# A change to a kernel

A Trainium2 kernel in raw Bass. Each change is traced through the code before it is run; then its result is given, and at the end why.

## The inputs

From the reference program:

~~~python
D_MODEL = 2048
BATCH = 1
SEQ = 256
DEPTH = 2
N_MIXERS = 4
WIDTH = D_MODEL
EPS = 1e-6
CONV_WIDTH = 31
HG_HEAD_DIM = 128
HG_HEADS = WIDTH // HG_HEAD_DIM
HG_CHUNK = 64
DA_HEAD_DIM = 128
DA_HEADS = WIDTH // (2 * DA_HEAD_DIM)
DA_V_DIM = 2 * DA_HEAD_DIM
ROPE_THETA = 500000.0
ROPE_DIM = DA_HEAD_DIM // 4
Q_BLOCK = 128
FN_GROUPS = 8
FN_GROUP_DIM = WIDTH // FN_GROUPS
N_CONV = len(range(0, DEPTH, N_MIXERS))
N_HGRN = len(range(1, DEPTH, N_MIXERS))
N_DIFF = len(range(2, DEPTH, N_MIXERS))
N_FNET = len(range(3, DEPTH, N_MIXERS))
DEPTH_2 = 1
NUM_MIXERS = 2
ATT_HEAD_DIM = 64
ATT_Q_HEADS = D_MODEL // ATT_HEAD_DIM
ATT_KV_HEADS = ATT_Q_HEADS // 8
ATT_GROUP = ATT_Q_HEADS // ATT_KV_HEADS
WINDOW = 128
ATT_BLOCK = WINDOW
ROPE_THETA_2 = 10000.0
QKV_WIDTH = (ATT_Q_HEADS + 2 * ATT_KV_HEADS) * ATT_HEAD_DIM
SSM_D_INNER = 2 * D_MODEL
SSM_HEAD_DIM = 64
SSM_HEADS = SSM_D_INNER // SSM_HEAD_DIM
SSM_GROUPS = 8
SSM_HEADS_PER_GROUP = SSM_HEADS // SSM_GROUPS
def setup_inputs(seed=0):
    out = dict(first_inputs(seed))
    for name, value in second_inputs(seed + 1).items():
        if name != "x":
            out[name + "_2"] = value
    return out
def setup_inputs(seed=0):
    import zlib
    import numpy as np
    out = dict(_drawn_inputs(seed))
    spreads = {}
    factors = {'conv_norm': 3.629,
     'conv_dw_b': 2.884,
     'conv_ln_g': 4.503,
     'conv_ln_b': 5.29,
     'hgrn_o_norm': 5.939,
     'mixer_norm_2': 8.0,
     'ffn_norm_2': 6.002,
     'attn_q_norm_2': 8.0,
     'attn_k_norm_2': 8.0,
     'attn_sinks_2': 41.104}
    for name, (base, spread) in spreads.items():
        noise = np.random.default_rng([zlib.crc32(name.encode()), seed]).standard_normal(out[name].shape)
        drawn = base * np.exp(spread * noise) if base else spread * noise
        out[name] = jnp.asarray(drawn.astype(out[name].dtype))
    for name, factor in factors.items():
        out[name] = (out[name] * factor).astype(out[name].dtype)
    return out
~~~

## The kernel

This version passes the check below. Parts that the changes do not touch are left out, as marked.

~~~python
from contextlib import ExitStack
import numpy as np
import concourse.bass as bass
from concourse import mybir
F32 = mybir.dt.float32
F32R = mybir.dt.float32r
I32 = mybir.dt.int32
ACT = mybir.ActivationFunctionType
ALU = mybir.AluOpType
AX = mybir.AxisListType
P = 128
D = 2048
S = 256
TB = S // P
KT = D // P
GC = 512
CK = 2
CPG = KT // CK
SLOTS = 4
EPS = 1e-6
# ... lines 21 to 25 left out
HPG = GC // P
HD = 64
QH = D // HD
KVH = QH // 8
D_FF = 5632
FKT = D_FF // P
FJ = D_FF // GC
FCH = FKT // CK
# ... lines 34 to 39 stand in the diff
    def __init__(self, iters, per_iter, chunk0, pair0, uses0, chunks=CPG, lead=0):
        self.chunk0, self.pair0, self.uses0 = chunk0, pair0, uses0
        assert iters == 1 or per_iter % 2 == 0
        self.uses_per = [sum(self.pair(k) == p for k in range(per_iter)) for p in range(2)]
        head = [(k, c) for cs in (range(chunks - 4), (chunks - 4, chunks - 3), (chunks - 2, chunks - 1))
                for k in range(lead) for c in cs]
        self.seq = head + [(k, c) for k in range(lead, per_iter) for c in range(chunks)]
        self.last = {k: i for i, (k, c) in enumerate(self.seq) if c == chunks - 1}
        self.chunks = chunks
        self.chunk1 = chunk0 + iters * len(self.seq)
# ... lines 50 to 52 left out
    def base(self, j):
        return self.chunk0 + j * len(self.seq)
    def done(self, j, k):
        return self.base(j) + self.last[k] + 1
    def use(self, j, k):
        return self.uses0[self.pair(k)] + j * self.uses_per[self.pair(k)] + k // 2
    def end(self, k):
        return self.last[k] + 1
# ... lines 61 to 70 left out
def is_first(j):
    return isinstance(j, int) and j == 0
class Hooks(dict):
    def put(self, tick, step):
        self.setdefault(tick, []).append(step)
        return self
    def later(self, ticks):
        return Hooks({t - ticks: steps for t, steps in self.items() if t >= ticks})
    def with_(self, other):
        for t, steps in other.items():
            self.setdefault(t, []).extend(steps)
        return self
def build(nc, t, out):
    ph = phases()
    ctx = ExitStack()
    with ctx:
        def sb(stack, name, shape, dt=F32):
            return stack.enter_context(nc.sbuf_tensor(name, shape, dt))
        def sem(name):
            return ctx.enter_context(nc.semaphore(name))
        raw = sb(ctx, "raw", [P, SLOTS, CK, GC])
        w_hi = sb(ctx, "w_hi", [P, SLOTS, CK, GC], F32R)
        w_lo = sb(ctx, "w_lo", [P, SLOTS, CK, GC], F32R)
        x = sb(ctx, "x", [P, TB, D])
        h_hi = sb(ctx, "h_hi", [P, KT, S], F32R)
        h_lo = sb(ctx, "h_lo", [P, KT, S], F32R)
# ... lines 97 to 108 stand in the diff
        lmask = sb(mix, "lmask", [P, len(LEVELS), P], I32)
        wmask = sb(mix, "wmask", [P, 3 * P])
        inv_freq = sb(mix, "inv_freq", [P, HD // 2])
        onorm = sb(mix, "onorm", [P, P])
        qkn = sb(mix, "qkn", [P, 2, HD])
# ... lines 114 to 121 stand in the diff
        cy = sb(conv_s, "cy", [P, KT, S])
        szt = sb(conv_s, "szt", [P, KT, S])
        atok = sb(conv_s, "atok", [P, TB, GC])
        sg = sb(conv_s, "sg", [P, TB, GC])
        xT = szt
        ln_std = sb(conv_s, "ln_std", [P, S])
# ... lines 128 to 131 left out
        qtok = sb(hs, "qtok", [P, TB, GC])
        aftok = sb(hs, "aftok", [P, TB, GC])
        abtok = sb(hs, "abtok", [P, TB, GC])
        vtok = sb(hs, "vtok", [P, TB, GC])
        sz = sb(hs, "sz", [P, TB, GC])
        qT = sb(hs, "qT", [P, HPG, S])
        kf = sb(hs, "kf", [P, HPG, S])
        kb = sb(hs, "kb", [P, HPG, S])
        Bc = sb(hs, "Bc", [P, HPG, S])
        Xc = sb(hs, "Xc", [P, HPG, S])
        E = sb(hs, "E", [P, 2, 2, HPG, S])
        ST = sb(hs, "ST", [P, 2, HPG, 2, P])
# ... lines 144 to 163 left out
        mix.close()
        f_hi = sb(ctx, "f_hi", [P, FKT, S], F32R)
        f_lo = sb(ctx, "f_lo", [P, FKT, S], F32R)
        acc = ctx.enter_context(nc.psum_tensor("acc", [P, 2, TB, GC], F32))
        T = ctx.enter_context(nc.psum_tensor("T", [P, 4, 512], F32))
        T01 = T[:, 0:2, :]
        T23 = T[:, 2:4, :]
        raw_in = [sem(f"raw_in{s}") for s in range(SLOTS)]
        hi_ready, split_ready, chunk_used = sem("hi_ready"), sem("split_ready"), sem("chunk_used")
        pair_free = [sem("pair_free0"), sem("pair_free1")]
        small_in, table_in, x_in = sem("small_in"), sem("table_in"), [sem(f"x_in{k}") for k in range(4)]
        const_ready, feat_in, xT_in = sem("const_ready"), sem("feat_in"), [sem(f"xT_in{k}") for k in range(4)]
        lb_diff, lb_ready = sem("lb_diff"), sem("lb_ready")
        x_done = sem("x_done")
        n_sq, n_ms, n_std, n_rstd, n_T, n_hi, n_lo = (sem(f"norm_{s}") for s in ("sq", "ms", "std", "rstd", "T", "hi", "lo"))
# ... lines 179 to 186 stand in the diff
            sem(f"att_{s}") for s in ("cs", "ang", "ev", "sq", "ss", "std", "rope", "T", "cp"))
        a_s, a_sm, a_m, a_p, a_sink, a_pt, a_ptc, a_o, a_y, a_yT, a_hi, a_lo = (
            sem(f"att_{s}") for s in ("s", "sm", "m", "p", "sink", "pt", "ptc", "o", "y", "yT", "yhi", "ylo"))
        f_g, f_y, f_T, f_h, f_l = (sem(f"ffn_{s}") for s in ("g", "y", "T", "hi", "lo"))
        out_ready, out_done = sem("out_ready"), sem("out_done")
        def rounded(ap):
            return ap.bitcast(F32)
        def flat(ap):
            return ap.rearrange("p a b -> p (a b)")
        def group_columns(k):
            return slice(k * GC, (k + 1) * GC)
        def slots(base, i):
            return base + i, i % SLOTS, base * (16 // SLOTS) + 16 * (i // SLOTS + 1)
        block = ctx.enter_context(nc.Block())
        @block.sync
        def _(sp):
# ... lines 203 to 207 left out
            def stream(name, j, source, hooks=None):
                base = ph[name].base(j)
                for i, (k, c) in enumerate(ph[name].seq):
                    for f in (hooks or {}).get(i, ()):
                        f()
                    n, slot, _ = slots(base, i)
                    W, col = source(k)
                    if not (isinstance(n, int) and n < SLOTS):
                        sp.wait_ge(split_ready, n - SLOTS + 1)
                    sp.dma_start(raw[:, slot, :, :], W[c * CK * P:(c + 1) * CK * P, bass.ds(col, GC)]
                                 .rearrange("(k p) n -> p k n", p=P)).then_inc(raw_in[slot], 16)
            W = t["conv_w_in"][0]
            def ab(j):
                at = Hooks()
                if is_first(j):
                    for k in range(4):
                        at.put(k, lambda k=k: turned_in(k)).put(4 + k, lambda k=k: x_rows_in(k))
                stream("conv_ab", j, lambda k: (W, k * D + j * GC), at)
# ... lines 226 to 228 left out
            stream("conv_z", 0, lambda k: (W, 2 * D + k * GC))
            stream("conv_out", 0, lambda k: (t["conv_w_out"][0], k * GC))
            with sp.Fori(0, 4) as j:
                stream("hgrn", j, lambda k: (t["hgrn_w_in"][0], k * D + j * GC))
            stream("hgrn_z", 0, lambda k: (t["hgrn_w_in"][0], 4 * D + k * GC))
            stream("hgrn_out", 0, lambda k: (t["hgrn_w_out"][0], k * GC))
            stream("kv_q", 0, lambda k: (t["attn_w_qkv_2"][0], (k - 1) * GC if k else D))
            stream("att_out", 0, lambda k: (t["attn_w_o_2"][0], k * GC))
            with sp.Fori(0, FJ) as j:
                stream("gate_up", j, lambda k: (t[("ffn_w_gate_2", "ffn_w_up_2")[k]][0], j * GC))
            stream("down", 0, lambda k: (t["ffn_w_down_2"][0], k * GC))
            for k in range(4):
                sp.wait_ge(out_ready, k + 1)
                sp.dma_start(out.rearrange("a (b p) d -> p (a b) d", p=P)[:, :, group_columns(k)],
                             x[:, :, group_columns(k)]).then_inc(out_done, 16)
# ... lines 244 to 257 stand in the diff
                                        ALU.subtract).then_inc(split_ready, 1)
                if n >= 16 and n % 16 == 3 and n < 80:
                    v_out(n // 16 - 1)
        @block.tensor
        def _(pe):
            def transposes(dst, src, done):
                for q in range(4):
                    for tb in range(TB):
                        at = (q % 2) * S + tb * P
                        last = nc.tensor.transpose(dst[:, q // 2, at:at + P], src[:, tb, q * P:(q + 1) * P], ident[:, :])
                last.then_inc(done, 1)
            def stream(name, j, hi, lo, hooks=None, need=None):
                p = ph[name]
                base = p.base(j)
                for i, (k, c) in enumerate(p.seq):
                    n, slot, _ = slots(base, i)
                    if need is not None and k == 0:
                        need(c)
                    if c == 0 and not (isinstance(p.use(j, k), int) and p.use(j, k) == 0):
                        pe.wait_ge(pair_free[p.pair(k)], 2 * p.use(j, k))
                    pe.wait_ge(split_ready, n + 1)
                    for kk in range(CK):
                        for tb in range(TB):
                            kt = c * CK + kk
                            o, a = acc[:, p.pair(k), tb, :], slice(tb * P, (tb + 1) * P)
                            nc.tensor.matmul(o, hi[:, kt, a], w_hi[:, slot, kk, :], start=kt == 0, stop=False)
                            nc.tensor.matmul(o, hi[:, kt, a], w_lo[:, slot, kk, :], start=False, stop=False)
                            last = nc.tensor.matmul(o, lo[:, kt, a], w_hi[:, slot, kk, :], start=False,
                                                    stop=kt == p.chunks * CK - 1)
                    last.then_inc(chunk_used, 1)
                    for f in (hooks or {}).get(i, ()):
                        f()
# ... lines 290 to 327 left out
            def mean():
                for half in range(2):
                    pe.wait_ge(c_tap, 3 * GROUP_TAPS + (half + 1) * HALF_TAPS)
                    for kt in (range(14), range(14, KT))[half]:
                        last = nc.tensor.matmul(T[:, 2, 0:S], ones[:, :], cy[:, kt, :], start=kt == 0, stop=kt == KT - 1)
                last.then_inc(c_mean, 1)
            def variance():
                for q in range(4):
                    pe.wait_ge(c_sq, q + 1)
                    for i in range(4):
                        last = nc.tensor.matmul(T[:, 3, 0:S], ones[:, :],
                                                (atok, sg)[q % 2].rearrange("p a (b c) -> p (a b) c", c=S)[:, i, :],
                                                start=q == 0 and i == 0, stop=q == 3 and i == 3)
                    last.then_inc(c_var, 1)
            at = Hooks().put(5, lambda: v_turn(3))
            for k in range(3):
                at.put(8 * k + 12, lambda k=k: z_turn(k))
            stream("conv_z", 0, h_hi, h_lo, at)
            z_turn(3)
            mean()
            variance()
            stream("conv_out", 0, y_hi, y_lo, x_turns("conv_out", 1, (c_zc, 8)), lambda c: pe.wait_ge(c_lo, c // 2 + 1))
# ... lines 350 to 371 stand in the diff
                for h in range(HPG):
                    v = lambda s: vtok[:, s, h * P:(h + 1) * P]
                    for tb in range(TB):
                        o = T[:, tb, h * P:(h + 1) * P]
                        nc.tensor.matmul(o, ST[:, 1, h, tb, :], v(tb), start=True, stop=False)
# ... lines 377 to 385 stand in the diff
                    stream("hgrn", j, h_hi, h_lo, x_turns("conv_out", 1, None).later(32), normed(1))
                else:
                    stream("hgrn", j, h_hi, h_lo, process(j - 1))
            qaai(0)
            qaai(1)
# ... lines 391 to 403 left out
            def k_turn():
                pe.wait_ge(a_rp, 1)
                for h in range(KVH):
                    for tb in range(TB):
                        last = nc.tensor.transpose(T[:, h // 2, (h % 2) * S + tb * P:(h % 2) * S + tb * P + P],
                                                   kdup[:, tb, h, :, :].rearrange("p a b -> p (a b)"), ident[:, :])
                last.then_inc(a_T, 1)
# ... lines 411 to 427 left out
            def turn_p(g, i):
                for h in (2 * i, 2 * i + 1):
# ... lines 430 to 434 left out
                    for b in range(3):
                        last = nc.tensor.transpose(T[:, h % 2, b * P:(b + 1) * P], sm[:, h, b * P:(b + 1) * P], ident[:, :])
                    last.then_inc(a_pt, 1)
# ... lines 438 to 479 left out
        def _(act):
            A = nc.scalar.activation
# ... lines 482 to 493 left out
            def stream(name, j, hooks=None):
                base = ph[name].base(j)
                for i in range(len(ph[name].seq)):
                    n, slot, loads = slots(base, i)
                    act.wait_ge(raw_in[slot], loads)
                    if not (isinstance(n, int) and n < SLOTS):
                        act.wait_ge(chunk_used, n - SLOTS + 1)
                    A(w_hi[:, slot, :, :], raw[:, slot, :, :], ACT.Copy).then_inc(hi_ready, 1)
                    for f in (hooks or {}).get(i, ()):
                        f()
            def evacuate(name, j, k, norm, dst, func=ACT.Copy, done=None):
                act.wait_ge(n_rstd, norm + 1)
                act.wait_ge(chunk_used, ph[name].done(j, k))
                for tb in range(TB):
                    A(dst[:, tb, :], acc[:, ph[name].pair(k), tb, :], func, scale=rs[:, norm, tb:tb + 1]).then_inc(pair_free[ph[name].pair(k)], 1)
                nc.scalar.drain().then_inc(done, 1)
            def x_hi(s, k):
# ... lines 511 to 514 left out
                for q in range(4):
                    kt = 4 * k + q
                    src = xT[:, kt, :] if s == 0 else T[:, q // 2, (q % 2) * S:(q % 2 + 1) * S]
                    last = A(h_hi[:, kt, :], src, ACT.Copy, scale=feat[:, kt, R_NORM0 + s:R_NORM0 + s + 1])
                last.then_inc(n_hi, 1)
            def x_squares(s, k):
# ... lines 521 to 525 left out
                for tb in range(TB):
                    last = A(fg[:, tb, :], x[:, tb, group_columns(k)], ACT.Square, accum_out=ssq[:, tb, k:k + 1])
                last.then_inc(n_sq, 1)
            def x_std(s):
                act.wait_ge(n_ms, s + 1)
                A(rms[:, 1, :], rms[:, 0, :], ACT.Sqrt, scale=1.0 / D, bias=eps[:, 0:1]).then_inc(n_std, 1)
# ... lines 532 to 538 left out
            def bounds_out():
                act.wait_ge(lb_diff, 2)
                for d in range(2):
                    A(lbt[:, d, 1, :], lbt[:, d, 0, :], ACT.Sigmoid, scale=-1.0)
                    A(lbt[:, d, 0, :], lbt[:, d, 0, :], ACT.Sigmoid).then_inc(lb_ready, 1)
            def pad_copy(j):
                act.wait_ge(c_T, j + 1)
                for b in range(2):
                    A(vpad[:, bass.ds(4 * j + 2 * b, 2), PAD:PAD + S], T[:, b, :].rearrange("p (a b) -> p a b", a=2),
                      ACT.Copy).then_inc(c_pad, 1)
            def v_steps(j):
                return Hooks().put(2, lambda: b_out(j)).put(6, lambda: pad_copy(j))
            def a_out(j):
                if not is_first(j):
                    act.wait_ge(c_T, j)
                evacuate("conv_ab", j, 0, 0, atok, ACT.Copy, c_a)
            def b_out(j):
                evacuate("conv_ab", j, 1, 0, sg, ACT.Sigmoid, c_sg)
            def ab(j):
                at = Hooks()
                if is_first(j):
# ... lines 560 to 566 stand in the diff
            ab(0)
            ab(1)
            with act.Fori(2, 4) as j:
                ab(j)
            def z_out(k):
                if k:
                    act.wait_ge(c_zT, k)
                evacuate("conv_z", 0, k, 0, sg, ACT.Silu, c_z)
            def z_copy(k):
                act.wait_ge(c_zT, k + 1)
                for b in range(2):
                    A(szt[:, 4 * k + 2 * b:4 * k + 2 * b + 2, :].rearrange("p a b -> p (a b)"), T[:, b, :],
                      ACT.Copy).then_inc(c_zc, 1)
# ... lines 580 to 583 left out
            def layer_norm():
                z_out(3)
                z_copy(3)
                for q in range(4):
# ... lines 588 to 590 left out
                    A(flat((atok, sg)[q % 2]), flat(cy[:, 4 * q:4 * q + 4, :]), ACT.Square).then_inc(c_sq, 1)
                act.wait_ge(c_var, 4)
                A(ln_std[:, :], T[:, 3, 0:S], ACT.Sqrt, bias=eps[:, 0:1]).then_inc(c_std, 1)
# ... lines 594 to 596 left out
            def ln_act(q):
                act.wait_ge(c_n, q + 1)
                for kt in range(4 * q, 4 * q + 4):
                    last = A(cy[:, kt, :], cy[:, kt, :], ACT.Silu, scale=feat[:, kt, R_LNG:R_LNG + 1], bias=feat[:, kt, R_LNB:R_LNB + 1])
                last.then_inc(c_act, 1)
            def ln_hi(q):
                act.wait_ge(c_g, q + 1)
                A(y_hi[:, 4 * q:4 * q + 4, :], cy[:, 4 * q:4 * q + 4, :], ACT.Copy).then_inc(c_hi, 1)
            at = Hooks().put(3, layer_norm).put(4, lambda: ln_hi(1)).put(4, lambda: ln_act(2)).put(5, lambda: ln_hi(2))
            at.put(5, lambda: ln_act(3)).put(6, lambda: ln_hi(3))
            stream("conv_out", 0, at.with_(x_norm("conv_out", 1)))
            def raw_out(j, k, dst):
                if not is_first(j):
                    if k < 3:
                        act.wait_ge(g_T, 3 * (j - 1) + k + 1)
                    else:
                        act.wait_ge(g_av, j)
                evacuate("hgrn", j, k, 1, dst, ACT.Copy, g_raw)
            def q_copy(j):
                act.wait_ge(g_T, 3 * j + 1)
                if not is_first(j):
                    act.wait_ge(g_mm, 9 * j)
                A(flat(qT[:, :, :]), flat(T01), ACT.Copy).then_inc(g_act, 1)
            def gates(j, d):
                act.wait_ge(g_T, 3 * j + 2 + d)
                if not is_first(j):
                    act.wait_ge(g_on, j)
                s = Bc[:, :, :] if d == 0 else E[:, 1, 0, :, :]
# ... lines 625 to 643 stand in the diff
                A(flat(E[:, 1, 1, :, :]), flat(T01), ACT.Square).then_inc(g_o, 1)
            def o_std(j):
# ... lines 646 to 657 stand in the diff
                for k, dst in enumerate((qtok, aftok, abtok)):
                    at.put(8 * k + 10, lambda k=k, dst=dst: raw_out(j, k, dst))
                stream("hgrn", j, at)
            qaai(0)
            qaai(1)
            with act.Fori(2, 4) as j:
# ... lines 664 to 668 left out
            def hz_hi(k):
                act.wait_ge(g_yT, k + 1)
                for b in range(2):
                    A(flat(y_hi[:, 4 * k + 2 * b:4 * k + 2 * b + 2, :]), T[:, 2 + b, :], ACT.Copy).then_inc(g_hi, 1)
            at = Hooks().put(0, lambda: raw_out(3, 3, vtok)).with_(process(3))
# ... lines 674 to 676 left out
            def sines():
                act.wait_ge(a_ang, 1)
                A(cs[:, 0, :, :].rearrange("p a b -> p (a b)"), ang[:, 0, :, :].rearrange("p a b -> p (a b)"), ACT.Sin)
                A(cs[:, 1, :, :].rearrange("p a b -> p (a b)"), ang[:, 1, :, :].rearrange("p a b -> p (a b)"), ACT.Sin).then_inc(a_cs, 1)
            stream("hgrn_out", 0, at.later(32).with_(x_norm("hgrn_out", 2)).put(16, sines))
            def q_out(g):
# ... lines 683 to 687 left out
                A(asq[:, :, 0:w], src[:, :, 0:w], ACT.Square).then_inc(a_sq, 1)
            def q_std(g):
                act.wait_ge(a_ss, g + 2)
                w = 2 * KVH if g < 0 else 16
                A(ast[:, 1, 0:w], ast[:, 0, 0:w], ACT.Sqrt, scale=1.0 / HD, bias=eps[:, 0:1]).then_inc(a_std, 1)
            def qk_copy(g):
                act.wait_ge(a_T, g + 2)
                dst = kT if g < 0 else aqT
                for b in range(2):
                    A(flat(dst[:, 2 * b:2 * b + 2, :]), T[:, b, :], ACT.Copy).then_inc(a_cp, 1)
# ... lines 698 to 706 left out
            def p_copy(g, i):
                for h in (2 * i, 2 * i + 1):
# ... lines 709 to 711 left out
                    A(PT[:, h % 2, :], T[:, h % 2, 0:3 * P], ACT.Copy).then_inc(a_ptc, 1)
            def y_out_hi(g):
                act.wait_ge(a_yT, g + 1)
                for b in range(2):
                    A(flat(y_hi[:, 4 * g + 2 * b:4 * g + 2 * b + 2, :]), T[:, 2 + b, :], ACT.Copy).then_inc(a_hi, 1)
# ... lines 717 to 739 left out
            def f_hi_out(j):
                act.wait_ge(f_T, j + 1)
                for b in range(2):
                    A(f_hi[:, bass.ds(4 * j + 2 * b, 2), :], T[:, b, :].rearrange("p (a b) -> p a b", a=2),
                      ACT.Copy).then_inc(f_h, 1)
# ... lines 745 to 753 left out
        def _(dve):
            V = nc.vector
            TT = nc.vector.tensor_tensor
            STT = nc.vector.scalar_tensor_tensor
            def settle():
                return nc.vector.drain()
            def stream(name, j, hooks=None):
                base = ph[name].base(j)
                for i in range(len(ph[name].seq)):
                    n, slot, _ = slots(base, i)
                    dve.wait_ge(hi_ready, n + 1)
                    TT(w_lo[:, slot, :, :], raw[:, slot, :, :], rounded(w_hi[:, slot, :, :]), ALU.subtract).then_inc(split_ready, 1)
                    for f in (hooks or {}).get(i, ()):
                        f()
            def low(dst, src, hi, done):
                TT(dst, src, rounded(hi), ALU.subtract).then_inc(done, 1)
            def x_lo(s, k):
                dve.wait_ge(n_hi, 4 * s + k + 1)
                for q in range(4):
                    kt = 4 * k + q
                    src = xT[:, kt, :] if s == 0 else T[:, q // 2, (q % 2) * S:(q % 2 + 1) * S]
                    last = STT(out=h_lo[:, kt, :], in0=src,
                               scalar=feat[:, kt, R_NORM0 + s:R_NORM0 + s + 1], in1=rounded(h_hi[:, kt, :]),
                               op0=ALU.mult, op1=ALU.subtract)
                last.then_inc(n_lo, 1)
            def residual(name, k):
                dve.wait_ge(chunk_used, ph[name].done(0, k))
                for tb in range(TB):
                    TT(x[:, tb, group_columns(k)], acc[:, ph[name].pair(k), tb, :], x[:, tb, group_columns(k)],
                       ALU.add).then_inc(pair_free[ph[name].pair(k)], 1)
                settle().then_inc(out_ready if name == "down" else x_done, 1)
            def x_sums(s):
                dve.wait_ge(n_sq, 4 * (s + 1))
                V.tensor_reduce(rms[:, 0, :], ssq[:, :, :], AX.X, ALU.add).then_inc(n_ms, 1)
            def x_rstd(s):
                dve.wait_ge(n_std, s + 1)
                V.reciprocal(rs[:, s, :], rms[:, 1, :]).then_inc(n_rstd, 1)
            def x_norm(name, s):
                at = Hooks()
                for k in range(4):
                    e = ph[name].end(k)
                    at.put(e + 2, lambda k=k: residual(name, k)).put(e + 5, lambda k=k: x_lo(s, k))
                return at.put(ph[name].end(3) + 4, lambda: x_sums(s)).put(ph[name].end(3) + 6, lambda: x_rstd(s))
            def taps(j):
                for i in range(GROUP_TAPS):
                    half, tap, q = i // HALF_TAPS, i % HALF_TAPS // 2, i % 2
                    kt = bass.ds(4 * j + 2 * half + q, 1)
                    v = flat(vpad[:, kt, tap:tap + S])
                    w = flat(feat[:, kt, tap:tap + 1])
                    y = T[:, 2 + half, q * S:(q + 1) * S]
                    if i == 0:
                        dve.wait_ge(c_pad, 2 * (j + 1))
                    if tap == 0:
                        V.tensor_scalar(y, v, w, flat(feat[:, kt, R_DWB:R_DWB + 1]), ALU.mult, ALU.add).then_inc(c_tap, 1)
                        continue
                    dve.wait_ge(c_tap, j * GROUP_TAPS + i - 1)
                    STT(out=flat(cy[:, kt, :]) if tap == TAPS - 1 else y, in0=v, scalar=w, in1=y, op0=ALU.mult,
                        op1=ALU.add).then_inc(c_tap, 1)
            def bounds_in():
# ... lines 813 to 823 stand in the diff
                return cy[:, 4 * q:4 * q + 4, :]
            def layer_norm():
                settle()
                dve.wait_ge(c_mean, 1)
                for q in range(4):
                    TT(block_of(q), block_of(q), T[:, 2, 0:S].unsqueeze(1).to_broadcast([P, 4, S]), ALU.subtract).then_inc(c_d, 1)
                dve.wait_ge(c_std, 1)
                V.reciprocal(ln_rstd[:, :], ln_std[:, :])
                settle()
                for q in range(4):
                    TT(block_of(q), block_of(q), ln_rstd[:, :].unsqueeze(1).to_broadcast([P, 4, S]), ALU.mult).then_inc(c_n, 1)
# ... lines 835 to 838 left out
            def ln_gate(q):
                dve.wait_ge(c_zc, 8)
                dve.wait_ge(c_act, q + 1)
                TT(block_of(q), block_of(q), szt[:, 4 * q:4 * q + 4, :], ALU.mult).then_inc(c_g, 1)
            def ln_lo(q):
                dve.wait_ge(c_hi, q + 1)
                low(y_lo[:, 4 * q:4 * q + 4, :], block_of(q), y_hi[:, 4 * q:4 * q + 4, :], c_lo)
            at = Hooks().put(3, layer_norm).put(4, lambda: ln_lo(1)).put(4, lambda: ln_gate(2)).put(5, lambda: ln_lo(2))
            at.put(5, lambda: ln_gate(3)).put(6, lambda: ln_lo(3))
# ... lines 848 to 874 stand in the diff
            def bounds(c):
                n = HPG * S // (2 * c)
# ... lines 877 to 919 stand in the diff
                V.tensor_reduce(ssh[:, 0, :], E[:, 1, 1, :, :].rearrange("p a (b c) -> p (a b) c", c=P), AX.X, ALU.add).then_inc(g_ss, 1)
            def o_scale(j):
                dve.wait_ge(g_std, j + 1)
                V.reciprocal(ssh[:, 2, :], ssh[:, 1, :])
                settle()
                e = E[:, 1, 0, :, :].rearrange("p a (b c) -> p (a b) c", c=P)
                TT(e, e, ssh[:, 2, :].unsqueeze(2).to_broadcast([P, 8, P]), ALU.mult)
                settle()
# ... lines 928 to 940 stand in the diff
                stream("hgrn", j, x_norm("conv_out", 1).later(32) if is_first(j) else process(j - 1))
            qaai(0)
            qaai(1)
            with dve.Fori(2, 4) as j:
                qaai(j)
            def gate(k):
                dve.wait_ge(g_on, k + 1)
                dve.wait_ge(g_z, k + 1)
                TT(sz[:, :, :], sz[:, :, :], o_all[:, k, :, :], ALU.mult).then_inc(g_y, 1)
            def z_lo(k):
                for b in range(2):
                    dve.wait_ge(g_hi, 2 * k + b + 1)
                    kk = slice(4 * k + 2 * b, 4 * k + 2 * b + 2)
                    low(flat(hy_lo[:, kk, :]), T[:, 2 + b, :], flat(y_hi[:, kk, :]), g_lo)
# ... lines 955 to 958 left out
            def angles():
                V.tensor_copy(posf[:, :], posi[:, :])
                settle()
# ... lines 962 to 987 left out
                settle().then_inc(a_ang, 1)
# ... lines 989 to 997 left out
            def sums(g):
                dve.wait_ge(a_sq, g + 2)
                nh = KVH if g < 0 else 8
                V.tensor_reduce(ast[:, 0, 0:TB * nh].rearrange("p (a b) -> p a b", a=TB),
                                asq[:, :, 0:nh * HD].rearrange("p a (b c) -> p a b c", c=HD), AX.X, ALU.add).then_inc(a_ss, 1)
            def rope(g):
# ... lines 1004 to 1029 left out
                settle().then_inc(a_rp, 1)
            def masked(g, half):
                for h in range(4 * half, 4 * half + 4):
# ... lines 1033 to 1035 left out
                    STT(out=sm[:, h, :], in0=T[:, h % 4, 0:3 * P], scalar=HD ** -0.5, in1=wmask[:, :],
                        op0=ALU.mult, op1=ALU.add).then_inc(a_sm, 1)
            def maxima(g):
# ... lines 1039 to 1050 left out
                settle().then_inc(a_m, 1)
            def finish(g):
# ... lines 1053 to 1060 left out
                TT(ay[:, :, :].rearrange("p a (b c) -> p (a b) c", c=HD), T23.rearrange("p a (b c) -> p (a b) c", c=HD),
                   ast[:, 6, :].unsqueeze(2).to_broadcast([P, 16, HD]), ALU.mult).then_inc(a_y, 1)
# ... lines 1063 to 1078 left out
            def u_out(j):
                dve.wait_ge(f_g, j + 1)
                dve.wait_ge(chunk_used, ph["gate_up"].done(j, 1))
                for tb in range(TB):
                    STT(out=fg[:, tb, :], in0=acc[:, ph["gate_up"].pair(1), tb, :], scalar=rs[:, 3, tb:tb + 1], in1=fg[:, tb, :],
                        op0=ALU.mult, op1=ALU.mult).then_inc(pair_free[ph["gate_up"].pair(1)], 1)
                settle().then_inc(f_y, 1)
# ... lines 1086 to 1134 left out
~~~

## The check

Each version is built for the chip and then run in the instruction-level simulator with its race detector on. The run must end, and the outputs must be finite and agree with the reference within bounds. A version can fail by a data race, a semaphore race, a deadlock, NaN or inf, wrong values, a read of memory that it has not written, or a refusal by the build. The simulator fills memory that was never written with NaN and refuses most reads of bytes that still belong to an earlier tile. The race detector takes semaphore waits and drains, with what follows from them, as order. Queue order serves between TensorE's matmuls and transposes, except in the row-tile case below; on another engine it does not order a compute instruction's write after an earlier compute instruction's read, whatever the distance. It also counts as data races, when nothing orders them, two engines on one PSUM bank and 32-partition quadrant, reads included; two matmuls from different row tiles of one tiling mode into one bank and quadrant; and two Pool instructions in which different Q7 cores both read or both write the same 16 partitions, the cores being counted from each operand's start partition. A wait on an engine's compute instruction covers its earlier compute instructions. Most reads of SBUF or PSUM bytes last written under another tensor's name are refused, padding included.

## Change 1, to the kernel above

~~~diff
--- before.py
+++ after.py
@@ -34,6 +34,8 @@
 LEVELS = [64, 32, 16, 8, 4, 2, 1]
 TWO_PI = 2 * np.pi
 LN_MIN = 2.0 ** -64
+FIRST_LOWS = 2 * CPG
+ACT_TAKES = 4
 (R_DWB, R_LNG, R_LNB, R_NORM0, R_NORM1, R_NORM2, R_NORM3, R_F0, R_F1, R_B0, R_B1) = range(TAPS, TAPS + 11)
 ROWS = TAPS + 11
 class Phase:
@@ -97,12 +99,12 @@
         fg = sb(ctx, "fg", [P, TB, GC])
         ident = sb(ctx, "ident", [P, P])
         feat = sb(ctx, "feat", [P, KT, ROWS])
-        eps = sb(ctx, "eps", [P, 1])
+        eps = sb(ctx, "eps", [P, 2])
         ssq = sb(ctx, "ssq", [P, TB, 4])
         rms = sb(ctx, "rms", [P, 2, TB])
         rs = sb(ctx, "rs", [P, 4, TB])
         none = sb(ctx, "none", [P, 2])
-        sb(ctx, "align_turned", [P, 24])
+        sb(ctx, "align_turned", [P, 56])
         mix = ExitStack()
         y_hi = sb(mix, "y_hi", [P, KT, S], F32R)
         ones = sb(mix, "ones", [P, P])
@@ -114,8 +116,9 @@
         sinks = sb(mix, "sinks", [P, QH])
         posi = sb(mix, "posi", [P, TB], I32)
         lbt = sb(mix, "lbt", [P, 2, 2, KT])
+        lbj = sb(mix, "lbj", [P, 2, 2, HPG])
         cs = sb(mix, "cs", [P, 2, TB, HD // 2])
-        sb(mix, "align_low", [P, 24])
+        sb(mix, "align_low", [P, 104])
         conv_s = ExitStack()
         y_lo = sb(conv_s, "y_lo", [P, KT, S], F32R)
         vpad = sb(conv_s, "vpad", [P, KT, VP])
@@ -179,8 +182,8 @@
         c_a, c_sg, c_v, c_T, c_pad, c_tap = (sem(f"conv_{s}") for s in ("a", "sg", "v", "T", "pad", "tap"))
         c_z, c_zT, c_zc, c_mean, c_d, c_sq, c_var, c_std, c_n, c_act, c_g, c_hi, c_lo = (
             sem(f"ln_{s}") for s in ("z", "zT", "zc", "mean", "d", "sq", "var", "std", "n", "act", "g", "hi", "lo"))
-        g_raw, g_T, g_act, g_aff, g_D, g_E, g_G, g_mm, g_S = (
-            sem(f"hgrn_{s}") for s in ("raw", "T", "act", "aff", "D", "E", "G", "mm", "S"))
+        g_raw, g_T, g_act, g_lb, g_D, g_E, g_G, g_mm, g_S = (
+            sem(f"hgrn_{s}") for s in ("raw", "T", "act", "lb", "D", "E", "G", "mm", "S"))
         g_av, g_o, g_ss, g_std, g_on, g_z, g_y, g_yT, g_hi, g_lo = (
             sem(f"hgrn_{s}") for s in ("av", "o", "ss", "std", "on", "z", "y", "yT", "yhi", "ylo"))
         a_cs, a_ang, a_ev, a_sq, a_ss, a_std, a_rp, a_T, a_cp = (
@@ -244,14 +247,16 @@
             sp.wait_ge(out_done, 64)
         @block.gpsimd
         def _(pool):
-            nc.gpsimd.memset(eps[:, :], EPS).then_inc(const_ready, 1)
+            nc.gpsimd.memset(eps[:, 0:1], EPS).then_inc(const_ready, 1)
+            nc.gpsimd.memset(eps[:, 1:2], LN_MIN).then_inc(const_ready, 1)
             nc.gpsimd.memset(ones[:, :], 1.0 / D).then_inc(const_ready, 1)
             nc.gpsimd.memset(vpad[:, :, :], 0.0).then_inc(const_ready, 1)
             def v_out(j):
                 pool.wait_ge(c_a, j + 1)
                 pool.wait_ge(c_sg, j + 1)
                 nc.gpsimd.tensor_tensor(atok[:, :, :], atok[:, :, :], sg[:, :, :], ALU.mult).then_inc(c_v, 1)
-            for n in range(ph["conv_out"].chunk0):
+            pool.wait_ge(split_ready, FIRST_LOWS)
+            for n in range(FIRST_LOWS, ph["conv_out"].chunk0):
                 pool.wait_ge(hi_ready, n + 1)
                 slot = n % SLOTS
                 nc.gpsimd.tensor_tensor(w_lo[:, slot, :, :], raw[:, slot, :, :], rounded(w_hi[:, slot, :, :]),
@@ -350,22 +355,22 @@
             def turn(j, i, src):
                 pe.wait_ge(g_raw, 4 * j + i + 1)
                 if i == 2:
-                    pe.wait_ge(g_act, 5 * j + 1)
+                    pe.wait_ge(g_act, 7 * j + 1)
                 elif i == 0 and not is_first(j):
                     pe.wait_ge(g_o, 2 * j)
                 transposes(T23 if i == 1 else T01, src, g_T)
-            def level(j, l):
-                pe.wait_ge(g_G, 9 * j + l + 1)
-                if l:
-                    pe.wait_ge(g_S, 9 * j + l)
-                e = E[:, l % 2, :, :, :]
+            def level(j, s):
+                pe.wait_ge(g_G, 9 * j + s + 1)
+                if s:
+                    pe.wait_ge(g_S, 9 * j + s)
+                e = E[:, (s + 1) % 2, :, :, :]
                 for h in range(HPG):
                     for b in range(2):
                         o = T[:, h // 2, (h % 2) * S + b * P:(h % 2) * S + b * P + P]
                         sl = slice(b * P, (b + 1) * P)
-                        tl = slice((1 - b) * P, (2 - b) * P) if l == 0 else sl
-                        q = qT[:, h, tl] if l == 1 else e[:, 1, h, tl]
-                        last = nc.tensor.matmul(o, e[:, 0, h, sl], q, start=True, stop=True)
+                        tl = slice((1 - b) * P, (2 - b) * P) if s == 1 else sl
+                        g, q = (e[:, 1, h, sl], qT[:, h, tl]) if s == 0 else (e[:, 0, h, sl], e[:, 1, h, tl])
+                        last = nc.tensor.matmul(o, g, q, start=True, stop=True)
                 last.then_inc(g_mm, 1)
             def av(j):
                 pe.wait_ge(g_S, 9 * j + 9)
@@ -377,9 +382,10 @@
                         last = nc.tensor.matmul(o, ST[:, 0, h, 1 - tb, :], v(1 - tb), start=False, stop=True)
                 last.then_inc(g_av, 1)
             def process(j):
-                at = Hooks().put(0, lambda: turn(j, 0, qtok)).put(1, lambda: turn(j, 1, aftok)).put(3, lambda: turn(j, 2, abtok))
-                for l in range(9):
-                    at.put(10 + 2 * l, lambda l=l: level(j, l))
+                at = Hooks().put(0, lambda: turn(j, 0, qtok)).put(1, lambda: turn(j, 1, aftok)).put(2, lambda: turn(j, 2, abtok))
+                at.put(7, lambda: level(j, 0))
+                for s in range(1, 9):
+                    at.put(10 + 2 * s, lambda s=s: level(j, s))
                 return at.put(28, lambda: av(j))
             def qaai(j):
                 if is_first(j):
@@ -560,7 +566,7 @@
                     for k in range(4):
                         at.put(k, lambda k=k: x_hi(0, k)).put(6 + k // 2, lambda k=k: x_squares(0, k))
                     at.put(8, lambda: x_std(0)).put(9, tables).put(12, bounds_out)
-                    act.wait_ge(const_ready, 3)
+                    act.wait_ge(const_ready, 4)
                 else:
                     at = v_steps(j - 1)
                 stream("conv_ab", j, at.put(10, lambda: a_out(j)))
@@ -625,19 +631,36 @@
                 a = (T23, T01)[d]
                 A(flat(s), flat(a), ACT.Sigmoid)
                 A(flat((kf, kb)[d][:, :, :]), flat(a), ACT.Sigmoid, scale=-1.0).then_inc(g_act, 1)
-            def ln(j, d):
-                act.wait_ge(g_aff, 2 * j + d + 1)
+            def ln_f(j, d):
+                act.wait_ge(g_lb, j + 1)
+                act.wait_ge(g_act, 7 * j + 3)
                 s = Bc[:, :, :] if d == 0 else E[:, 1, 0, :, :]
-                A(flat(s), flat(s), ACT.Ln).then_inc(g_act, 1)
-            def exp(j, l):
-                act.wait_ge(g_D, 8 * j + max(l, 1))
-                e = E[:, l % 2, :, :, :].rearrange("p a b c -> p (a b c)")
+                for h in range(HPG):
+                    last = A(s[:, h, :], s[:, h, :], ACT.Ln, scale=lbj[:, d, 1, h:h + 1], bias=lbj[:, d, 0, h:h + 1])
+                last.then_inc(g_act, 1)
+            def ln_k(j, d):
+                act.wait_ge(g_G, 9 * j + 1)
+                k = (kf, kb)[d]
+                for h in range(HPG):
+                    last = A(k[:, h, :], k[:, h, :], ACT.Ln, scale=lbj[:, d, 1, h:h + 1], bias=eps[:, 1:2])
+                last.then_inc(g_act, 1)
+            def exp(j, s):
+                act.wait_ge(g_D, 8 * j + s)
+                e = E[:, (s + 1) % 2, :, :, :].rearrange("p a b c -> p (a b c)")
                 A(e, e, ACT.Exp).then_inc(g_E, 1)
-            def take(j, l):
-                act.wait_ge(g_mm, 9 * j + l + 1)
-                if l == 0 and not is_first(j):
+            def take(j, s):
+                act.wait_ge(g_mm, 9 * j + s + 1)
+                if s == 0 and not is_first(j):
                     act.wait_ge(g_av, j)
-                A(ST[:, l, :, :, :].rearrange("p a b c -> p (a b c)"), flat(T01), ACT.Copy).then_inc(g_S, 1)
+                if s < 2:
+                    A(ST[:, 1 - s, :, :, :].rearrange("p a b c -> p (a b c)"), flat(T01), ACT.Copy).then_inc(g_S, 1)
+                    return
+                c = LEVELS[s - 2]
+                for i in range(P // c):
+                    r, o = slice(i * c, (i + 1) * c), (i ^ 1) * c
+                    last = A(ST[r, 1, :, :, o:o + c].rearrange("p a b c -> p (a b) c"),
+                             flat(T01[r, :, :]).rearrange("p (a c) -> p a c", c=P)[:, :, o:o + c], ACT.Copy)
+                last.then_inc(g_S, 1)
             def o_out(j):
                 act.wait_ge(g_av, j + 1)
                 A(flat(E[:, 1, 0, :, :]), flat(T01), ACT.Copy).then_inc(g_o, 1)
@@ -646,12 +669,14 @@
                 act.wait_ge(g_ss, j + 1)
                 A(ssh[:, 1, :], ssh[:, 0, :], ACT.Sqrt, scale=1.0 / P, bias=eps[:, 0:1]).then_inc(g_std, 1)
             def process(j):
-                at = Hooks().put(3, lambda: q_copy(j)).put(4, lambda: gates(j, 0)).put(6, lambda: gates(j, 1))
-                at.put(6, lambda: ln(j, 0)).put(8, lambda: ln(j, 1)).put(10, lambda: exp(j, 0))
-                for l in range(2):
-                    at.put(13 + 2 * l, lambda l=l: take(j, l))
-                for l in range(2, 9):
-                    at.put(11 + 2 * l, lambda l=l: exp(j, l))
+                at = Hooks().put(3, lambda: q_copy(j)).put(4, lambda: gates(j, 0)).put(5, lambda: gates(j, 1))
+                for d in range(2):
+                    at.put(6 + d, lambda d=d: ln_f(j, d)).put(8 + d, lambda d=d: ln_k(j, d))
+                at.put(10, lambda: take(j, 0))
+                for s in range(1, 9):
+                    at.put(11 + 2 * s, lambda s=s: exp(j, s))
+                    if s < ACT_TAKES:
+                        at.put(13 + 2 * s, lambda s=s: take(j, s))
                 return at.put(30, lambda: o_out(j)).put(31, lambda: o_std(j))
             def qaai(j):
                 at = x_norm("conv_out", 1).later(32) if is_first(j) else Hooks().put(0, lambda: raw_out(j - 1, 3, vtok)).with_(process(j - 1))
@@ -813,11 +838,11 @@
                 for d, (r0, r1) in enumerate(((R_F0, R_F1), (R_B0, R_B1))):
                     TT(lbt[:, d, 0, :], feat[:, :, r1], feat[:, :, r0], ALU.subtract).then_inc(lb_diff, 1)
             dve.wait_ge(feat_in, 16)
+            at = Hooks()
             for k in range(4):
-                x_lo(0, k)
-            x_sums(0)
-            x_rstd(0)
-            bounds_in()
+                at.put(k, lambda k=k: x_lo(0, k))
+            at.put(7, lambda: x_sums(0)).put(8, lambda: x_rstd(0)).put(9, bounds_in)
+            stream("conv_ab", 0, at)
             with dve.Fori(0, 4) as j:
                 taps(j)
             def block_of(q):
@@ -848,27 +873,41 @@
             dve.wait_ge(split_ready, ph["conv_out"].chunk0)
             stream("conv_out", 0, at.with_(x_norm("conv_out", 1)))
             dve.wait_ge(lb_ready, 2)
+            V.tensor_scalar(lbt[:, :, 0, :], lbt[:, :, 0, :], LN_MIN, None, ALU.max)
+            settle()
             dve.wait_ge(table_in, 16 * 8)
-            def affine(j, d):
-                dve.wait_ge(g_act, 5 * j + (2, 3)[d])
-                k = (kf, kb)[d]
-                s = Bc if d == 0 else E[:, 1, 0, :, :]
+            def bounds_of(j):
+                if not is_first(j):
+                    dve.wait_ge(g_act, 7 * j)
+                V.tensor_copy(lbj[:, :, :, :], lbt[:, :, :, bass.ds(4 * j, 4)]).then_inc(g_lb, 1)
+            def diagonal(j):
+                dve.wait_ge(g_lb, j + 1)
+                dve.wait_ge(g_act, 7 * j + 3)
                 for h in range(HPG):
-                    lb = lbt[:, d, 0, bass.ds(4 * j + h, 1)]
-                    ob = lbt[:, d, 1, bass.ds(4 * j + h, 1)]
-                    V.tensor_scalar(s[:, h, :], s[:, h, :], ob, lb, ALU.mult, ALU.add)
-                    V.tensor_scalar(k[:, h, :], k[:, h, :], ob, None, ALU.mult)
-                settle()
-                s = s[:, :, :].rearrange("p a b -> p (a b)")
-                V.tensor_scalar(s, s, LN_MIN, None, ALU.max).then_inc(g_aff, 1)
-            def scans(j):
-                dve.wait_ge(g_act, 5 * j + 5)
+                    V.tensor_scalar(E[:, 1, 1, h, :], kf[:, h, :], lbj[:, 0, 1, h:h + 1], None, ALU.mult)
+                settle()
+                for h in range(HPG):
+                    last = STT(out=E[:, 1, 1, h, :], in0=kb[:, h, :], scalar=lbj[:, 1, 1, h:h + 1],
+                               in1=E[:, 1, 1, h, :], op0=ALU.mult, op1=ALU.add)
+                last.then_inc(g_G, 1)
+            def scan_f(j):
+                dve.wait_ge(g_act, 7 * j + 4)
+                for h in range(HPG):
+                    V.tensor_tensor_scan(Bc[:, h, :], Bc[:, h, :], Bc[:, h, :], 0.0, ALU.add, ALU.bypass)
+            def scan_b(j):
+                dve.wait_ge(g_act, 7 * j + 5)
                 lf = E[:, 1, 0, :, :]
                 for h in range(HPG):
-                    V.tensor_tensor_scan(Bc[:, h, :], Bc[:, h, :], Bc[:, h, :], 0.0, ALU.add, ALU.bypass)
                     V.tensor_tensor_scan(Xc[:, h, 1:S], lf[:, h, 0:S - 1], lf[:, h, 0:S - 1], 0.0, ALU.add, ALU.bypass)
                 V.memset(Xc[:, :, 0:1], 0.0)
                 settle()
+            def keys(j, d):
+                dve.wait_ge(g_act, 7 * j + 6 + d)
+                if d == 0:
+                    TT(kf[:, :, :], kf[:, :, :], Bc[:, :, :], ALU.subtract)
+                else:
+                    TT(kb[:, :, :], kb[:, :, :], Xc[:, :, :], ALU.add)
+                    settle()
             def halves(a, c):
                 v = a.rearrange("p h (b two c) -> p (h b) two c", two=2, c=c)
                 return v[:, :, 0, :], v[:, :, 1, :]
@@ -877,43 +916,33 @@
                 f = halves(Bc[:, :, :], c)[0][:, :, c - 1:c]
                 b = halves(Xc[:, :, :], c)[1][:, :, 0:1]
                 return f.to_broadcast([P, n, c]), b.to_broadcast([P, n, c])
-            def width(l):
-                return P if l == 0 else LEVELS[l - 2]
-            def diffs(j, l):
-                e = E[:, l % 2, :, :, :]
-                if l >= 2:
-                    dve.wait_ge(g_mm, 9 * j + l - 1)
-                if l == 1:
-                    TT(e[:, 0, :, :], kf[:, :, :], kb[:, :, :], ALU.add)
-                    return
-                c = width(l)
+            def width(s):
+                return P if s == 1 else LEVELS[s - 2]
+            def diffs(j, s):
+                e = E[:, (s + 1) % 2, :, :, :]
+                if s >= 2:
+                    dve.wait_ge(g_mm, 9 * j + s - 1)
+                c = width(s)
                 rf, rb = bounds(c)
-                fl, fr = halves(Bc[:, :, :], c)
-                bl, br = halves(Xc[:, :, :], c)
+                fr, bl = halves(Bc[:, :, :], c)[1], halves(Xc[:, :, :], c)[0]
+                kl, kr = halves(kf[:, :, :], c)[0], halves(kb[:, :, :], c)[1]
                 gl, gr = halves(e[:, 0, :, :], c)
                 ql, qr = halves(e[:, 1, :, :], c)
-                TT(gl, rf, fl, ALU.subtract)
-                TT(gr, br, rb, ALU.subtract)
+                TT(gl, rf, kl, ALU.add)
+                TT(gr, kr, rb, ALU.subtract)
                 TT(ql, rb, bl, ALU.subtract)
                 TT(qr, fr, rf, ALU.subtract).then_inc(g_D, 1)
-            def weigh(j, l):
-                if l == 1:
-                    settle().then_inc(g_G, 1)
-                    return
-                e = E[:, l % 2, :, :, :]
-                dve.wait_ge(g_E, 8 * j + max(l, 1))
-                c = width(l)
-                gl, gr = halves(e[:, 0, :, :], c)
-                TT(gl, gl, halves(kf[:, :, :], c)[0], ALU.mult)
-                TT(gr, gr, halves(kb[:, :, :], c)[1], ALU.mult)
+            def weigh(j, s):
+                e = E[:, (s + 1) % 2, :, :, :]
+                dve.wait_ge(g_E, 8 * j + s)
                 TT(e[:, 1, :, :], e[:, 1, :, :], qT[:, :, :], ALU.mult).then_inc(g_G, 1)
-            def take(j, l):
-                settle()
-                dve.wait_ge(g_mm, 9 * j + l + 1)
+            def take(j, s):
+                settle()
+                dve.wait_ge(g_mm, 9 * j + s + 1)
                 ps = flat(T01)
                 V.memset(none[:, :], 0.0)
                 V.copy_predicated(ST[:, 1, :, :, :].rearrange("p a b c -> p (a b) c"),
-                                  lmask[:, l - 2, :].unsqueeze(1).to_broadcast([P, 8, P]),
+                                  lmask[:, s - 2, :].unsqueeze(1).to_broadcast([P, 8, P]),
                                   ps.rearrange("p (a c) -> p a c", c=P)).then_inc(g_S, 1)
             def o_norm(j):
                 dve.wait_ge(g_o, 2 * (j + 1))
@@ -928,13 +957,14 @@
                 TT(o_all[:, bass.ds(j, 1), :, :].rearrange("p z a (b c) -> p (z a b) c", c=P), e,
                    onorm[:, :].unsqueeze(1).to_broadcast([P, 8, P]), ALU.mult).then_inc(g_on, 1)
             def process(j):
-                at = Hooks().put(5, lambda: affine(j, 0)).put(7, lambda: affine(j, 1)).put(9, lambda: scans(j)).put(9, lambda: diffs(j, 0))
-                for l in range(9):
-                    if l > 2:
-                        at.put(11 + 2 * l, lambda l=l: take(j, l - 1))
-                    at.put(11 + 2 * l, lambda l=l: weigh(j, l))
-                    if l < 8:
-                        at.put(11 + 2 * l, lambda l=l: diffs(j, l + 1))
+                at = Hooks().put(2, lambda: bounds_of(j)).put(6, lambda: diagonal(j)).put(8, lambda: scan_f(j)).put(9, lambda: scan_b(j))
+                at.put(10, lambda: keys(j, 0)).put(11, lambda: keys(j, 1)).put(12, lambda: diffs(j, 1))
+                for s in range(1, 9):
+                    if s > ACT_TAKES:
+                        at.put(11 + 2 * s, lambda s=s: take(j, s - 1))
+                    at.put(11 + 2 * s, lambda s=s: weigh(j, s))
+                    if s < 8:
+                        at.put(12 + 2 * s, lambda s=s: diffs(j, s + 1))
                 at.put(29, lambda: take(j, 8))
                 return at.put(30, lambda: o_norm(j)).put(31, lambda: o_scale(j))
             def qaai(j):
~~~

### Trace

1. Hunks in order.
 - Constants `FIRST_LOWS = 16` and `ACT_TAKES = 4`.
 - `eps` becomes [P,2]; `align_turned` 24→56, new `lbj` [P,2,2,4], `align_low` 24→104.
 - Semaphore `g_aff` is replaced by `g_lb`.
 - Pool: a fourth constant memset; the low-split loop starts at chunk 16 behind `split_ready >= 16`.
 - PE: turn 2 moves from tick 3 to 2, `level` is renumbered with the diagonal as s=0 at tick 7, and the E parity is flipped.
 - ACT: `const_ready` 4; `ln_f`, `ln_k`, `exp`, `take` with sliced copies for s=2,3.
 - DVE: streams the first 16 splits with x_lo hooks; lbt clamp, `bounds_of`, `diagonal`, `scan_f`, `scan_b`, `keys`; new `diffs`/`weigh`/schedule.

2. Space. The base stack: 49152+16384+32768+4096+512+2688 = 105600, five small tensors at 32 bytes each if padded to 32, and 224 of alignment gives 105984. The mix part: 16384+512+3584+1536+128+512+512+128+32+256+64+512+416 = 24576, so 130560. Printed hs tensors qtok..sz, qT..Xc, E and ST take 65536, and `o_all` and `ssh` (shapes inferred from use) 16384+96: 212576 against about 212,800 (about 208 KiB). It fits by a little over 200 bytes. Lines 128-131 and 144-163 are left out, so a full total cannot be formed; growth is 128 + 384 = 512 bytes. The conv stack ends near 208256 and closes easily. A residual risk stays here.

3. Can the hand-over of `split_ready` race? DVE runs `stream("conv_ab", 0, at)`: 2 chunks-groups × 8 = 16 increments. Pool's `pool.wait_ge(split_ready, FIRST_LOWS)` passes only after all 16, so its increments are ordered after DVE's. `v_out(0)` is at n=19, still inside Pool's loop. DVE later waits for `conv_out.chunk0`, unchanged.

4. Does the new first stream deadlock? With four slots, ACT and DVE may reach hook t+4 when PE has finished chunk t. `x_lo(0,k)` at tick k needs `x_hi` at ACT tick k; tick 3 needs no `chunk_used`. `x_sums` at 7 needs `x_squares` at ACT 6 and 7; ACT's chunk 7 needs `chunk_used` 4, met by PE with splits 0 to 3. Row loads at sp hook 7 need only `split_ready` 3. `x_std` at ACT 8 needs n_ms from DVE 7; `x_rstd` at DVE 8 follows it; `bounds_in` at 9 precedes `bounds_out` at ACT 12. No cycle. w_lo reuse on DVE is covered through `hi_ready`, since ACT waited `chunk_used`.

5. Constants: Pool increments four times and ACT waits for 4. The two eps memsets touch different bytes on the same cores. Both columns are written before ACT reads either.

6. Counting `g_act`: q_copy, gates×2, ln_f×2, ln_k×2 = 7 per j. For j=0: diagonal waits 3, scan_f 4, scan_b 5, keys 6 and 7. ACT order is ticks 3,4,5,6,7,8,9, which matches. For j=3 the base is 21. PE's turn 2 waits `7*j+1`, met by q_copy, before overwriting T01. `g_G`: 1+8 = 9; `g_D`, `g_E` 8; `g_mm` 9; `g_S` 9, with ACT s=0..3 and DVE s=4..7 in the loop plus take 8 at tick 29. No level is taken twice or missed.

7. `lbj`: who writes it first? `bounds_of(0)` at DVE tick 2, from lbt clamped and settled after `lb_ready` 2. ACT waits `g_lb >= j+1`. Rewriting at j+1 waits `g_act >= 7(j+1)`, which includes ln_k; ln_k waited on diagonal's `g_G`, so DVE's own reads are covered too. The copy's access is [P,2,2,4], both sides in SBUF.

8. In-place chains. Diagonal writes E[:,1,1] after gates waited `g_on`, so older uses are finished; there is a settle between product and sum. ln_k overwrites kf and kb only after `g_G >= 9j+1`. scan_f writes Bc, scan_b ends in settle, then `keys(j,0)` reads Bc; `keys(j,1)` settles before `diffs(j,1)`. diffs(2) writes E[:,1]: scan_b's read is drained, and PE's diagonal read is covered by `g_mm >= 9j+1`. diffs(3) writes E[:,0] after `g_mm >= 9j+2`. diffs(8) waits for 9j+7, level 6, which has the same parity. These close.

9. T01 as two PSUM banks: level 0 waits for `g_G`, whose chain includes gates(1)'s read. Level s waits `g_S >= 9j+s`, so all sliced ACT copies of take s-1 are complete, the increment being on the last. DVE does not touch these banks until take 4, which waits `g_mm >= 9j+5`, itself behind ACT's take 3. av waits 9j+9. No two engines overlap there.

10. The sliced takes: s=2, c=64: rows 0..63 take columns 64..127, rows 64..127 take 0..63. s=3, c=32: rows 0,32,64,96 with columns 32,0,96,64. Starts are at quadrants, and the flat T01 order h·256+b·128 matches ST's (h,b) merge. This equals the sibling-block selection that the level masks would make, as the halves arithmetic implies; lmask's contents are not printed. ST[:,1] is filled by take 0 first, ST[:,0] by take 1 (`1 - s`), as av expects.

11. Arithmetic. Old left key: kf·exp(rf−Bc). New: exp(rf + ln kf − Bc), with kf −= Bc. Right: exp(ln kb + Xc − rb), with kb += Xc. ln_k includes the factor ob by its scale and 2^-64 by its bias, so Ln never sees zero. ln_f has lb clamped to 2^-64, equal to the former max up to a negligible term. The exponents are at most about zero, so no overflow. weigh now multiplies only the query half, as the keys are already included. Diagonal uses unlogged kf·ob_f + kb·ob_b with qT, sl on both sides; the swapped tl is now at s == 1, the cross-block level. Right.

12. Ticks of process: PE level 1 at 12 needs DVE 13 and ACT 13, within +4. PE level s at 10+2s needs take s−1 at 11+2s and weigh at 11+2s. Tick 15 on ACT lists take(1) before exp(2); exp(2) needs diffs(2) from DVE 14, which needs only level 0. ACT take(0) at 10 needs PE 7, which needs DVE 6 and ACT 5. At s=8, exp is at 27, level at 26, take 8 at 29, av at PE 28, o_out at 30. No cycle.

13. Weighing. No fault follows from the printed lines. The riskiest new access is DVE's `diffs(j, 2)` overwriting the diagonal's operand in E[:,1,1]; `dve.wait_ge(g_mm, 9 * j + s - 1)` closes it. What remains is the unseen allocation total and extra rounding through Ln and Exp. The forecast is a pass.

Verdict before the run: it passes the check (chance of passing: 86 in 100).

### Result

The version passed the check. It also gave the right result on a Trainium2 chip.

## Why change 1 passed

A near version failed with a data race:

~~~text
RaceCondition: Single-core race (core 0)
READ(lbj) without proper synchronization with prior op WRITE(lbj) which is DVE instruction #644, but this READ is only synchronized with DVE instructions through #643.
Prior Instruction I-14004 : DVE TensorCopy out=[dt.float32@lbj_set:[[16, 128], [1, 16]]] in=[dt.float32@lbt_set:[[64, 128], [16, 4], [1, 4]]]  update:S[hgrn_lb]++1
[cut]
~~~

From that version to this one:

~~~diff
--- before.py
+++ after.py
@@ -119,5 +119,5 @@
         lbj = sb(mix, "lbj", [P, 2, 2, HPG])
         cs = sb(mix, "cs", [P, 2, TB, HD // 2])
-        sb(mix, "align_low", [P, 24])
+        sb(mix, "align_low", [P, 104])
         conv_s = ExitStack()
         y_lo = sb(conv_s, "y_lo", [P, KT, S], F32R)
@@ -882,4 +882,5 @@
                 V.tensor_copy(lbj[:, :, :, :], lbt[:, :, :, bass.ds(4 * j, 4)]).then_inc(g_lb, 1)
             def diagonal(j):
+                dve.wait_ge(g_lb, j + 1)
                 dve.wait_ge(g_act, 7 * j + 3)
                 for h in range(HPG):
~~~

The easiest break is DVE's own read-after-write on `lbj`. `bounds_of(j)` at tick 2 writes it with `V.tensor_copy(...)`, which increments `g_lb`. `diagonal(j)` at tick 6 reads `lbj[:, 0, 1, h:h + 1]` as a scalar on the same engine, and no `settle()` is printed between them. `dve.wait_ge(g_lb, j + 1)` in `diagonal` orders the pair.

The near version lacked that line, and its message names the write: DVE TensorCopy #644 from `lbt` to `lbj`, updating `hgrn_lb`, with the read synchronized only through #643. The reader is not named; it is likely `diagonal`'s first `V.tensor_scalar`.

Its other wait, `g_act >= 7 * j + 3`, reaches back through `gates(j, 1)` and `turn(j, 2, abtok)` at PE tick 2, so to DVE's tick-2 split, which is issued just before the copy. That fits #643. ACT's own `g_lb` wait comes later, in `ln_f`.

The rule comes from the message and the stated check: waits and drains give order, and DVE program order does not. The Trainium skill's VectorE page also says the automatic drain does not make a same-engine read-after-write safe, but it measured one intervening DVE op as enough. The near version has splits in between, and its effect on a chip is not run.

The trace in hindsight. Steps 6 to 9 carried the forecast by counting the semaphores and chaining the reuses, and those counts recompute. Step 7 asked about `lbj` but closed only ACT's reads and the later overwrite. It never tested DVE's read in `diagonal` after DVE's write, so the deciding wait went unquoted, and step 13 ranked `diffs(j, 2)` as riskiest.

Step 12 is false at one value: "level s at 10+2s needs take s−1 at 11+2s". For s=1, `take(j, 0)` is at tick 10, not 13, which harms nothing.

Step 2 rested partly on left-out lines and inferred shapes, and step 10 on an unprinted mask. The pass settles the doubts about allocation and Ln/Exp rounding.

To carry over. When a change makes VectorE copy per-iteration scalars into a small buffer that VectorE itself also reads, check that a wait that covers the copy (on its semaphore, or one that follows from the copy or a later VectorE compute instruction) or a drain stands before that read, and not only before the other engine's reads.
